# A change to a kernel

A Trainium2 kernel in Tile. Each change is traced through the code before it is run; then its result is given, and at the end why.

## The inputs

From the reference program:

~~~python
D_MODEL = 1024
BATCH = 1
SEQ = 1024
DEPTH = 1
DEC_BATCH = 1
DEC_SEQ = 32
PAST_LEN = 512
CHUNK = 64
MIX_WIDTH = D_MODEL
GLA_WIDTH = MIX_WIDTH // 2
GLA_HEADS = 4
GLA_DV = GLA_WIDTH // GLA_HEADS
GLA_DK = GLA_DV // 2
GLA_KEY_WIDTH = GLA_HEADS * GLA_DK
GLA_RANK = 16
GLA_GATE_TEMP = 16.0
GMLP_WIDTH = MIX_WIDTH - GLA_WIDTH
GMLP_GROUPS = 4
GMLP_GROUP_DIM = GMLP_WIDTH // GMLP_GROUPS
GMLP_CHUNK = 128
D_FF = 4 * D_MODEL
N_IN = 2 * GLA_KEY_WIDTH + 2 * GLA_WIDTH + GLA_RANK + 2 * GMLP_WIDTH
DN_ALPHA = (2 * DEPTH) ** 0.25
DN_BETA = (8 * DEPTH) ** -0.25
LN_EPS = 1e-5
RMS_EPS = 1e-6
kernel_name = "hybrid_gla_gmlp_streaming_encoder_step"
_first_inputs = setup_inputs
_narrow_inputs = setup_inputs
~~~

The reference program's inputs, by name, type and shape:

~~~text
x_prompt: float32 [1, 1024, 1024]
x_sample: float32 [1, 32, 1024]
state_gla: float32 [1, 1, 4, 64, 128]
c_prompt: float32 [1, 1024]
c_sample: float32 [1, 1024]
ln_in_g: float32 [1024]
ln_in_b: float32 [1024]
w_ada: float32 [1, 1024, 6144]
b_ada: float32 [1, 6144]
w_in: float32 [1, 1024, 2576]
w_gate2: float32 [1, 16, 256]
b_gate2: float32 [1, 256]
gla_norm_g: float32 [1, 128]
gmlp_ln_g: float32 [1, 512]
gmlp_ln_b: float32 [1, 512]
w_spatial: float32 [1, 4, 128, 128]
b_spatial: float32 [1, 4, 128]
w_o: float32 [1, 1024, 1024]
b_o: float32 [1, 1024]
ln1_g: float32 [1, 1024]
ln1_b: float32 [1, 1024]
w_up: float32 [1, 1024, 4096]
b_up: float32 [1, 4096]
w_down: float32 [1, 4096, 1024]
b_down: float32 [1, 1024]
ln2_g: float32 [1, 1024]
ln2_b: float32 [1, 1024]
~~~

## The kernel

This version passes the check below. Parts that the changes do not touch are left out, as marked.

~~~python
import math
from contextlib import ExitStack
import numpy as np
import concourse.bacc as _bacc
import concourse.bass as bass
import concourse.tile as tile
from concourse import mybir
from concourse.bass_utils import run_bass_kernel_spmd as _run
F32 = mybir.dt.float32
F32R = mybir.dt.float32r
U32 = mybir.dt.uint32
AF = mybir.ActivationFunctionType
ALU = mybir.AluOpType
AX = mybir.AxisListType
PSUM = bass.MemoryType.PSUM
DRAM = bass.MemoryType.DRAM
P = 128
D = 1024
T = 1056
KT = 8
ALPHA = 2.0 ** 0.25
LN_EPS = 1e-5
RMS_EPS = 1e-6
GCLAMP = -640.0
RSH = 2.0 ** -16
BLK = [(0, 384), (384, 384), (768, 288)]
WIN = [[(0, 128, 0), (128, 128, 0), (256, 128, 0)],
       [(0, 128, 0), (128, 128, 0), (256, 128, 0)],
       [(0, 128, 0), (128, 128, 0), (256, 32, 1)]]
SEG = [[(0, 384, 0)], [(0, 384, 0)], [(0, 256, 0), (256, 32, 1)]]
PV = {}
_o = 0
for _n, _w in (("c_p", 8), ("c_s", 8), ("b_ada", 48), ("ln_in_g", 8), ("ln_in_b", 8), ("b_o", 8),
               ("ln1_g", 8), ("ln1_b", 8), ("b_down", 8), ("b_up", 32), ("b_gate2", 2), ("gla_norm_g", 1)):
    PV[_n] = (_o, _w)
    _o += _w
NPV = _o
U_Q, U_K, U_R, U_ZU, U_V, U_ZV, U_O, U_UP, U_DN, U_ADA = 0, 2, 4, 8, 12, 16, 20, 28, 60, 92
NU = 92 + 48
class Order:
    def __init__(self):
        self.now = 0.0
        self.streams = []
    def add(self, gen, prio):
        s = [prio, self.now, gen, None]
        self.streams.append(s)
        self.streams.sort(key=lambda x: x[0])
        return s
    def run(self, until):
        while until in self.streams:
            best = None
            for s in self.streams:
                if s[3] is not None and not s[3]():
                    continue
                if s[1] <= self.now:
                    best = s
                    break
                if best is None or s[1] < best[1]:
                    best = s
            assert best is not None, "no stream can go on"
            self.now = max(self.now, best[1])
            best[3] = None
            try:
                r = next(best[2])
            except StopIteration:
                self.streams.remove(best)
                continue
            if callable(r):
                best[3] = r
            elif isinstance(r, float):
                best[1] = max(self.now, r)
            else:
                self.now += r[0]
                best[1] = self.now + r[1]
def cost(n):
    return max(n / 2.4, 106.0) + 2.0
def build(tc, io):
    nc = tc.nc
    V, S, G, PE, DM = nc.vector, nc.scalar, nc.gpsimd, nc.tensor, nc.sync
    order = Order()
    ctx = ExitStack()
    with ctx:
        ctx.enter_context(tc.manual_schedule(engines={mybir.EngineType.PE}))
        cst = ctx.enter_context(tc.tile_pool(name="cst", bufs=1))
        actp = ctx.enter_context(tc.tile_pool(name="actp", bufs=1))
        dram = ctx.enter_context(tc.tile_pool(name="dram", bufs=1, space=DRAM))
        sm = ctx.enter_context(tc.tile_pool(name="sm", bufs=4))
        wp = ctx.enter_context(tc.tile_pool(name="wp", bufs=1))
        cur = {}
        bufs_of = {"t1": 2, "tmp": 2}
        def mm():
            return cur["ps"].tile([P, 512], F32, tag="mm", name="mm", bufs=cur["mm"])
        pv = cst.tile([P, NPV], F32, name="pv")
        DM.dma_start(pv, io["pv"])
        ident = cst.tile([P, P], F32, name="ident")
        DM.dma_start(ident, io["ident"])
        mhalf = cst.tile([P, 1], F32, name="mhalf")
        V.memset(mhalf, -0.5)
        def col(name, k, n=1):
            o = PV[name][0]
            return pv[:, o + k:o + k + n]
        def colb(ap, w):
            return ap.rearrange("p (k o) -> p k o", o=1).to_broadcast([P, w, 2])
        def bc2(name, k=0, w=None):
            w = w or PV[name][1]
            return colb(col(name, k, w), w)
        def split(hl, st):
            S.copy(hl[:, 0], st)
            V.tensor_tensor(hl[:, 1], st, hl[:, 0].bitcast(F32), ALU.subtract)
        class Units:
            def __init__(self, us):
                self.us, self.raw, self.hl, self.i = us, [], [], 0
            def ahead(self, nl, ns):
                while len(self.raw) < min(nl, len(self.us)) or len(self.hl) < min(ns, len(self.us)):
                    if len(self.raw) - len(self.hl) < 2 and len(self.raw) < min(nl, len(self.us)):
                        st = wp.tile([P, 1024], F32, tag="wst", name="wst", bufs=2)
                        DM.dma_start(st, io["w"][self.us[len(self.raw)]])
                        self.raw.append(st)
                    else:
                        hl = wp.tile([P, 2, 1024], F32R, tag="whl", name="whl", bufs=3)
                        split(hl, self.raw[len(self.hl)])
                        self.hl.append(hl)
            def get(self, u, n=1):
                assert self.us[self.i] == u, (self.us[self.i], u)
                r0 = self.i
                self.i += n
                self.ahead(r0 + 5, r0 + 3)
                return self.hl[r0:self.i] if n > 1 else self.hl[r0]
        sc = cst.tile([P, KT, 32], F32, name="sc")
        V.memset(sc, 0.0)
        S.activation(sc[:, :, 0], col("c_p", 0, 8), AF.Silu)
        S.activation(sc[:, :, 1], col("c_s", 0, 8), AF.Silu)
        mod = cst.tile([P, 48, 2], F32, name="mod")
        def ada_half(pt, h, units):
            for k in range(KT):
                g = k % 4
                PE.matmul(pt[32 * g:32 * g + 32, 256 * h:256 * h + 256], sc[:, k],
                          units[k // 4][:, 256 * (k % 4):256 * (k % 4) + 256],
                          start=(k < 4), stop=(k >= 4), tile_position=(0, 32 * g))
        def ada_ev(pt, pool, bufs):
            ev = pool.tile([P, 512], F32, tag="ge", name="adaev", bufs=bufs)
            V.tensor_copy(ev, pt)
            return ev
        def ada_fin(ev, t0s):
            tp = mm()
            for t in range(4):
                PE.transpose(tp[:, 128 * t:128 * t + 128], ev[:, 128 * t:128 * t + 128], ident)
            tv = tp.rearrange("p (t g c) -> p t c g", t=4, g=4)
            for h, t0 in enumerate(t0s):
                dst = mod[:, t0:t0 + 2, :]
                V.tensor_reduce(dst, tv[:, 2 * h:2 * h + 2, 0:2, :], AX.X, ALU.add)
                V.tensor_tensor(dst, dst, bc2("b_ada", t0, 2), ALU.add)
        def modc(c, k=0, w=8):
            return mod[:, 8 * c + k:8 * c + k + w, :]
        def vec(name):
            return cst.tile([P, KT, 2], F32, name=name)
        def row_stats(src, n):
            st = sm.tile([P, 2, 6], F32, tag="bst", name="bst")
            for i, s_ in enumerate(src):
                V.bn_stats(st[:n, i], s_)
            mv = sm.tile([P, 2], F32, tag="mv", name="mv")
            V.bn_aggr(mv[:n], st[:n, :len(src)])
            rs = sm.tile([P, 1], F32, tag="rs", name="rs")
            G.tensor_scalar(rs[:n], mv[:n, 1:2], LN_EPS, None, ALU.add)
            G.tensor_tensor(rs[:n], rs[:n], mhalf[:n], ALU.pow)
            nb = sm.tile([P, 1], F32, tag="nb", name="nb")
            V.tensor_scalar(nb[:n], mv[:n, 0:1], rs[:n], -1.0, ALU.mult, ALU.mult)
            return rs, nb
        def turn(tiles, b, k):
            pt = mm()
            for (off, n, _), t in zip(WIN[b], tiles):
                PE.transpose(pt[:, off:off + n], t[:n, 128 * k:128 * k + 128], ident[:n, :n])
            return pt
        def split_affine(dst, pt, k, b, av, cv, tmp):
            for off, n, c in SEG[b]:
                V.tensor_scalar(tmp[:, off:off + n], pt[:, off:off + n], av[:, k, c:c + 1], cv[:, k, c:c + 1],
                                ALU.mult, ALU.add)
            for off, n, c in SEG[b]:
                S.activation(dst[:, 0, k, off:off + n], pt[:, off:off + n], AF.Identity,
                             scale=av[:, k, c:c + 1], bias=cv[:, k, c:c + 1])
            n = BLK[b][1]
            G.tensor_tensor(dst[:, 1, k, :n], tmp[:, :n], dst[:, 0, k, :n].bitcast(F32), ALU.subtract)
        PASS = ((0, 0), (0, 1), (1, 0))
        def fm_mm(pt, hl, act, n, korder, done):
            ks = list(korder)
            for i, k in enumerate(ks):
                for j, (a, b_) in enumerate(PASS):
                    PE.matmul(pt[:, :n], hl[:, a, 128 * k:128 * k + 128], act[:, b_, k, :n],
                              start=(i == 0 and j == 0), stop=(i == 7 and j == 2))
                if i % 2 == 1:
                    if i == 7:
                        done(pt)
                    yield 6 * cost(n), 0
        def fm_tile(hl, act, n, done, korder=range(KT)):
            yield from fm_mm(mm(), hl, act, n, korder, done)
        def tm_part(pt, hls, act, off, n, width, ks):
            per = 1024 // width
            for k in ks:
                hl, kk = hls[k // per], k % per
                for j, (a, b_) in enumerate(PASS):
                    PE.matmul(pt[:n, :width], act[:, a, k, off:off + n],
                              hl[:, b_, width * kk:width * kk + width],
                              start=(k == 0 and j == 0), stop=(k == 7 and j == 2))
        hT = [actp.tile([P, 2, KT, BLK[b][1]], F32R, tag=f"act{b}", name=f"hT{b}") for b in range(3)]
        mix = [None] * 3
        base = dram.tile([KT, P, T], F32, name="base")
        def proj_act(u0, ms, func, pool, tag):
            for m in ms:
                hl = wu.get(u0 + m)
                for b in range(3):
                    n = BLK[b][1]
                    def done(pt):
                        if func == AF.Gelu:
                            ge = pool.tile([P, 384], F32, tag=tag, name="gu", bufs=bufs_of[tag])
                            S.activation(ge[:, :n], pt[:, :n], func)
                            V.tensor_tensor(mix[b][:, 4 + m], mix[b][:, 4 + m], ge[:, :n], ALU.mult)
                        else:
                            S.activation(mix[b][:, m], pt[:, :n], func)
                    yield from fm_tile(hl, hT[b], n, done)
        a1, c1 = vec("a1"), vec("c1")
        ag, ab = cst.tile([P, KT], F32, name="ag"), cst.tile([P, KT], F32, name="ab")
        main_units = ([U_ZU + m for m in range(4)] + [U_R + m for m in range(4)]
# ... lines 223 to 229 left out
        with tc.tile_pool(name="pa", bufs=1, reuse_waits="tile") as pa, \
                tc.tile_pool(name="psa", bufs=1, space=PSUM, reuse_waits="tile") as psa:
            cur["ps"], cur["mm"] = psa, 8
            xs, at = {}, {}
            sent = [0.0]
            def loaded(key, nbytes):
                sent[0] = max(sent[0], order.now) + nbytes / 290.0
                at[key] = sent[0] + 3000.0
            def load_x(b, wi, t):
                off, n, _ = WIN[b][wi]
                s0 = BLK[b][0] + off
                DM.dma_start(t[:n], io["x"][s0:s0 + n])
                xs[b, wi] = t
                loaded(("x", b, wi), n * 4096)
            def x_tile():
                return pa.tile([P, D], F32, tag="x", name="x", bufs=5)
            def norm_x(b, wi):
                n, t = WIN[b][wi][1], xs[b, wi]
                rs, nb = row_stats([t[:n, 0:512], t[:n, 512:1024]], n)
                S.activation(t[:n], t[:n], AF.Identity, scale=rs[:n], bias=nb[:n])
            f0 = actp.tile([P, 3, 1024], F32, tag="fm0", name="st0")
            f1 = actp.tile([P, 3, 1024], F32, tag="fm1", name="st1")
            f2 = actp.tile([P, 2, 1024], F32, tag="fm2", name="st2")
            stage = [f0[:, i] for i in range(3)] + [f1[:, i] for i in range(3)] + [f2[:, i] for i in range(2)]
            for _ in range(3):
                t = wp.tile([P, 2, 1024], F32, tag="whl", name="wst2", bufs=3)
                stage += [t[:, 0], t[:, 1]]
            ua, zraw, zvw = [], [], []
            def load_ada(kp):
                r = []
                for i, (cb, j) in enumerate(((4 + kp, 0), (4 + kp, 1), (kp, 0), (kp, 1))):
                    if not stage:
                        f = actp.tile([P, 2, 1024], F32, tag="fm0", name="st3")
                        stage.extend([f[:, 0], f[:, 1]])
                    t = stage.pop(0)
                    DM.dma_start(t, io["w"][U_ADA + 2 * cb + j])
                    r.append(t)
                ua.append(r)
                loaded(("ada", kp), 4 * 524288)
            def load_zv(i):
                st = wp.tile([P, 1024], F32, tag="wst", name="wst", bufs=2)
                DM.dma_start(st, io["w"][U_ZV + i])
                zraw.append(st)
                loaded(("zv", i), 524288)
            load_x(0, 0, x_tile())
            load_ada(0)
            load_x(0, 1, x_tile())
            load_x(0, 2, x_tile())
            load_zv(0)
            load_ada(1)
            load_zv(1)
            load_x(1, 0, x_tile())
            load_ada(2)
            load_zv(2)
            load_x(1, 1, x_tile())
            load_ada(3)
            load_zv(3)
            wsT = pa.tile([P, 4, 128], F32, name="wsT")
            DM.dma_start(wsT, io["wsT"])
            tril = pa.tile([P, 128], F32, name="tril")
            DM.dma_start(tril, io["trilT"])
            gl_g = pa.tile([P, 512], F32, name="gl_g")
            gl_b = pa.tile([P, 512], F32, name="gl_b")
            DM.dma_start(gl_g, io["gmlp_g"].to_broadcast([P, 512]))
            DM.dma_start(gl_b, io["gmlp_b"].to_broadcast([P, 512]))
            bsp = pa.tile([P, 4, 128], F32, name="bsp")
            DM.dma_start(bsp, io["b_sp"].to_broadcast([P, 512]).rearrange("p (g i) -> p g i", g=4))
            loaded("consts", 10 * 131072)
            def x_late():
                yield lambda: adak[0] >= 3
                for a_, b_ in (((1, 2), (2, 0)), ((2, 1), (2, 2))):
                    t = wp.tile([P, 2, 1024], F32, tag="whl", name="xw", bufs=3)
                    load_x(*a_, t[:, 0])
                    load_x(*b_, t[:, 1])
            V.tensor_scalar(ag, col("ln_in_g", 0, 8), ALPHA, None, ALU.mult)
            V.tensor_scalar(ab, col("ln_in_b", 0, 8), ALPHA, None, ALU.mult)
            adak, hk, xn = [0], [0, 0, 0], {}
            def ada_first():
                for kp in range(4):
                    yield at["ada", kp]
                    pt = mm()
                    ada_half(pt, 0, ua[kp][0:2])
                    ada_half(pt, 1, ua[kp][2:4])
                    ev = ada_ev(pt, pa, 3)
                    yield 2050, 900
                    ada_fin(ev, (8 + 2 * kp, 2 * kp))
                    k = 2 * kp
                    r = slice(k, k + 2)
                    V.scalar_tensor_tensor(a1[:, r], modc(1, k, 2), 1.0, bc2("ln_in_g", k, 2), ALU.add, ALU.mult)
                    V.scalar_tensor_tensor(c1[:, r], modc(1, k, 2), 1.0, bc2("ln_in_b", k, 2), ALU.add, ALU.mult)
                    V.tensor_tensor(c1[:, r], c1[:, r], modc(0, k, 2), ALU.add)
                    yield 450, 0
                    adak[0] = kp + 1
            def x_rows():
                for b in range(3):
                    for wi in range(3):
                        yield lambda: ("x", b, wi) in at
                        yield at["x", b, wi]
                        norm_x(b, wi)
                        yield 0, 500
                        xn[b, wi] = 1
            def zv_split():
                for i in range(4):
                    yield at["zv", i]
                    hl = pa.tile([P, 2, 1024], F32R, tag="zvw", name="zvw", bufs=4)
                    split(hl, zraw[i])
                    zvw.append(hl)
                yield at["consts"]
                V.tensor_tensor(wsT, wsT, tril.rearrange("p (o i) -> p o i", o=1).to_broadcast([P, 4, 128]), ALU.mult)
            def to_h():
                for b in range(3):
                    yield lambda: all((b, wi) in xn for wi in range(3))
                    n_ = BLK[b][1]
                    if b:
                        yield 0, 2500
                    for k in range(KT):
                        yield lambda: adak[0] > k // 2
                        pt = turn([xs[b, wi] for wi in range(3)], b, k)
                        tmp = pa.tile([P, 384], F32, tag="t1", name="t1", bufs=2)
                        split_affine(hT[b], pt, k, b, a1, c1, tmp)
                        bs = pa.tile([P, 384], F32, tag="bs", name="bs", bufs=2)
                        S.activation(bs[:, :n_], pt[:, :n_], AF.Identity, scale=ag[:, k:k + 1], bias=ab[:, k:k + 1])
                        DM.dma_start(base[k, :, BLK[b][0]:BLK[b][0] + n_], bs[:, :n_])
                        yield 3 * 110, 900
                        hk[b] = k + 1
            mixed = [0]
            def mix_tiles():
                if not mixed[0]:
                    mixed[0] = 1
                    mix[:] = [actp.tile([P, KT, BLK[b][1]], F32, tag=f"fm{b}", name=f"mix{b}") for b in range(3)]
            def zv_rows(pt, b, off, n, c):
                ge = pa.tile([P, 512], F32, tag="ge", name="ge", bufs=3)
                S.activation(ge[:n], pt[:n], AF.Gelu)
                rs, nb = row_stats([ge[:n]], n)
                V.tensor_scalar(ge[:n], ge[:n], rs[:n], nb[:n], ALU.mult, ALU.add)
                G.tensor_tensor(ge[:n], ge[:n], gl_g[:n], ALU.mult)
                V.tensor_tensor(ge[:n], ge[:n], gl_b[:n], ALU.add)
                if c:
                    DM.dma_start(io["v_s"], ge[:n])
                return ge
            def zv_mix(ge, b, off, n):
                mix_tiles()
                sp = mm()
                for g in range(4):
                    PE.matmul(sp[:, 128 * g:128 * g + n], ge[:n, 128 * g:128 * g + 128], wsT[:n, g, :n],
                              start=True, stop=True)
                V.tensor_tensor(mix[b][:, 4:8, off:off + n],
                                sp.rearrange("p (g i) -> p g i", g=4)[:, :, :n], bsp[:, :, :n], ALU.add)
            spat = [0]
            def zv_tail(pt, b, wi):
                off, n, c = WIN[b][wi]
                ge = zv_rows(pt, b, off, n, c)
                yield 0, 7000
                zv_mix(ge, b, off, n)
                yield 900, 0
                spat[0] += 1
            def zv_main():
                zp = [mm() for _ in range(3)]
                for k in range(KT):
                    yield lambda: hk[0] > k and len(zvw) > k // 2
                    if k % 2 == 0:
                        yield 0, 1000
                    for wi in range(3):
                        tm_part(zp[wi], zvw, hT[0], 128 * wi, 128, 512, (k,))
                        if k == 7:
                            order.add(zv_tail(zp[wi], 0, wi), 1)
                        yield 3 * cost(512), 0
                for b in (1, 2):
                    for wi, (off, n, c) in enumerate(WIN[b]):
                        pt = mm()
                        for k in range(0, KT, 2):
                            yield lambda: hk[b] > k + 1
                            tm_part(pt, zvw, hT[b], off, n, 512, (k, k + 1))
                            if k == 6:
                                order.add(zv_tail(pt, b, wi), 1)
                            yield 6 * cost(512), 0
                yield lambda: spat[0] >= 7
                yield from proj_act(U_ZU, (0,), AF.Gelu, pa, "t1")
                yield lambda: spat[0] == 9
            def prefetch():
                yield lambda: hk[2] == 8
                wu.ahead(2, 2)
            m = order.add(zv_main(), 5)
            order.add(x_rows(), -2)
            order.add(ada_first(), -1)
            order.add(x_late(), -1)
            order.add(zv_split(), 0)
            order.add(to_h(), 2)
            order.add(prefetch(), 3)
            order.run(m)
            mix_tiles()
        with tc.tile_pool(name="pb", bufs=1, reuse_waits="tile") as pb, \
                tc.tile_pool(name="psb", bufs=1, space=PSUM, reuse_waits="tile") as psb:
            cur["ps"], cur["mm"] = psb, 4
            wgl = pb.tile([P, KT, 16], F32, name="wgl")
            wg2 = pb.tile([96, 256], F32, name="wg2")
            wgr = pb.tile([P, KT, 32], F32R, name="wgr")
            msk = pb.tile([P, 4, 32], U32, name="msk")
            ones = pb.tile([P, P], F32, name="ones")
            cb_ = pb.tile([P, 3], F32, name="cb")
            glr = pb.tile([96, 384], F32, name="glr")
            att_t = [pb.tile([P, 2, 128], F32, name=f"att{i}") for i in range(2)]
            cmp_t = [pb.tile([P, 2, 32], F32, name=f"cmp{i}") for i in range(2)]
            DM.dma_start(wgl, io["w_glr"])
            DM.dma_start(wg2, io["w_g2"])
            DM.dma_start(msk, io["msk"])
            def consts_b():
                V.tensor_copy(wgr[:, :, 0:16], wgl)
                V.tensor_tensor(wgr[:, :, 16:32], wgl, wgr[:, :, 0:16].bitcast(F32), ALU.subtract)
                G.memset(ones, 1.0)
                G.memset(cb_[:, 0:1], 1.0)
                G.memset(cb_[:, 1:2], RMS_EPS * RSH)
                G.memset(cb_[:, 2:3], 0.5 * math.log(RSH))
                for t in att_t + cmp_t:
                    G.memset(t, 0.0)
            exp_set = []
            def act(*a, **k):
                with tc.issue_after(exp_set[0]):
                    S.activation(*a, **k)
            class Pair:
                def __init__(self, p):
                    self.p = p
                    self.q, self.k, self.v, self.b, self.dd = [], [], [], [], []
                    self.st = [pb.tile([P, 128], F32, name=f"st{p}{c}") for c in range(2)]
                    DM.dma_start(self.st[1], io["state"][128 * p:128 * p + 128])
                    self.elem = 0
                    self.out = 0
                    self.normed = 0
            prs = [Pair(0), Pair(1)]
            def tmp384(name):
                return pb.tile([P, 384], F32, tag="tmp", name=name, bufs=2)
            def proj_glr():
                for b in range(3):
                    n = BLK[b][1]
                    pt = mm()
                    for k in range(KT):
                        for j in range(2):
                            PE.matmul(pt[:32, :n], wgr[:, k], hT[b][:, j, k, :n], start=(k == 0 and j == 0),
                                      stop=(k == 7 and j == 1))
                    V.tensor_copy(glr[32 * b:32 * b + 32, :n], pt[:32, :n])
                    yield 16 * cost(n), 0
            def proj_qk(pr, which):
                lst = getattr(pr, which)
                hl = wu.get((U_Q if which == "q" else U_K) + pr.p)
                for b in range(3):
                    n = BLK[b][1]
                    if pr.p and b > 0:
                        yield lambda: prs[0].elem >= 3 * b
                    def done(pt):
                        t = pb.tile([P, 384], F32, tag=which, name=which, bufs=4)
                        if which == "q":
                            S.mul(t[:, :n], pt[:, :n], 0.125)
                        else:
                            S.copy(t[:, :n], pt[:, :n])
                        lst.append(t)
                    yield from fm_tile(hl, hT[b], n, done)
            def proj_v(pr):
                hls = wu.get(U_V + 2 * pr.p, 2)
                for b in range(3):
                    for wi, (off, n, c) in enumerate(WIN[b]):
                        if pr.p:
                            yield lambda: prs[0].out > 3 * b + wi
                        pt = mm()
                        for ks in ((0, 1, 2, 3), (4, 5, 6, 7)):
                            tm_part(pt, hls, hT[b], off, n, 256, ks)
                            if ks[0]:
                                t = pb.tile([P, 256], F32, tag="v", name="v", bufs=9)
                                S.copy(t[:n], pt[:n, :256])
                                pr.v.append(t)
                            yield 12 * cost(256), 0
            def gate(pr):
                p = pr.p
                for b in range(3):
                    n = BLK[b][1]
                    yield lambda: prs[0].elem + prs[1].elem >= 3 * (3 * p + b - 1)
                    pt = mm()
                    r = slice(32 * b, 32 * b + 32)
                    PE.matmul(pt[:, :n], wg2[r, 128 * p:128 * p + 128], glr[r, :n], start=True, stop=True,
                              tile_position=(32 * b, 0))
                    e = tmp384("e")
                    bg = col("b_gate2", p)
                    S.activation(e[:, :n], pt[:, :n], AF.Abs, bias=bg)
                    act(e[:, :n], e[:, :n], AF.Exp, scale=-1.0)
                    act(e[:, :n], e[:, :n], AF.Ln, bias=cb_[:, 0:1])
                    g = tmp384("g")
                    V.tensor_scalar(g[:, :n], pt[:, :n], bg, 0.0, ALU.add, ALU.min)
                    V.tensor_tensor(g[:, :n], g[:, :n], e[:, :n], ALU.subtract)
                    bb = pb.tile([P, 384], F32, tag="b", name="b", bufs=4)
                    for off, w, _ in WIN[b]:
                        V.tensor_tensor_scan(bb[:, off:off + w], ones[:, :w], g[:, off:off + w], 0.0, ALU.mult, ALU.add)
                    dd = pb.tile([P, 2, 384], F32, tag="dd", name="dd", bufs=2)
# ... lines 521 to 527 left out
                    G.tensor_scalar(dd[:, 1, :n], dd[:, 0, :n], -1.0, None, ALU.mult)
                    pr.b.append(bb)
                    pr.dd.append(dd)
                    yield 4 * cost(n), 0
            R16 = 1.0 / 16.0
            LV = (64, 32, 16, 8, 4)
            def elem(pr, b, wi):
                off, w, _ = WIN[b][wi]
                cs = slice(off, off + w)
                q, k, bb, dd = pr.q[b][:, cs], pr.k[b][:, cs], pr.b[b][:, cs], pr.dd[b][:, :, cs]
                l0 = 0 if w == 128 else 2
                z = pb.tile([P, 5, 128], F32, tag="z", name="z", bufs=2)
                x = pb.tile([P, 4, 128], F32, tag="xx", name="xx", bufs=2)
                el = pb.tile([P, 1], F32, tag="el", name="el", bufs=2)
                last = bb[:, w - 1:w]
                G.tensor_tensor(x[:, 2, :w], last.to_broadcast([P, w]), bb, ALU.subtract)
                zs = [z[:, i, :w].rearrange("p (n h s) -> p n h s", h=2, s=LV[i]) for i in range(5) if i >= l0]
                hv = lambda t, s: t.rearrange("p (n h s) -> p n h s", h=2, s=s)
                for i in range(l0, 5):
                    s = LV[i]
                    zz, bv, nn = zs[i - l0], hv(bb, s), w // (2 * s)
                    pvt = bv[:, :, 0, s - 1:s].to_broadcast([P, nn, s])
                    G.tensor_tensor(zz[:, :, 1], bv[:, :, 1], pvt, ALU.subtract)
                    G.tensor_tensor(zz[:, :, 0], pvt, bv[:, :, 0], ALU.subtract)
                act(x[:, 0:2, :w], dd, AF.Exp, scale=R16)
                act(x[:, 2, :w], x[:, 2, :w], AF.Exp, scale=R16)
                act(x[:, 3, :w], bb, AF.Exp, scale=R16)
                act(el, last, AF.Exp, scale=R16)
                act(z[:, l0:5, :w], z[:, l0:5, :w], AF.Exp, scale=R16)
                V.tensor_tensor(x[:, 0, :w], x[:, 0, :w], q, ALU.mult)
                V.tensor_tensor(x[:, 1, :w], x[:, 1, :w], k, ALU.mult)
# ... lines 559 to 565 left out
                pr.elem += 1
                return z, x, el
            wcount = [0]
            def gram(pr, b, wi, zx):
# ... lines 570 to 574 left out
                gt = psb.tile([P, 2, 512], F32, tag="g", name="gt", bufs=1)
                for hd in range(2):
                    r = slice(64 * hd, 64 * hd + 64)
                    for li in range(4):
                        kz, qz = (z[:, li + 2], z[:, li + 2]) if li < 3 else (x[:, 1], x[:, 0])
                        for g in range(w // 32):
                            cs = slice(32 * g, 32 * g + 32)
                            PE.matmul(gt[32 * g:32 * g + 32, hd, 32 * li:32 * li + 32], kz[r, cs], qz[r, cs],
                                      start=True, stop=True, tile_position=(64 * hd, 32 * g))
                    if w == 128:
                        PE.matmul(gt[0:64, hd, 128:192], z[r, 0, 0:64], z[r, 0, 64:128],
                                  start=True, stop=True, tile_position=(64 * hd, 0))
                        for g in range(2):
                            o2 = 64 * g
                            PE.matmul(gt[o2:o2 + 32, hd, 192:224], z[r, 1, o2:o2 + 32], z[r, 1, o2 + 32:o2 + 64],
                                      start=True, stop=True, tile_position=(64 * hd, o2))
                kt = mm()
                PE.transpose(kt[:w, :128], x[:, 2, :w], ident)
                ks = pb.tile([P, 128], F32, tag="ks", name="ks", bufs=2)
                S.copy(ks[:w], kt[:w, :128])
                for li in range(4):
                    V.copy_predicated(cmp[:w], msk[:w, li:li + 1, :].to_broadcast([w, 2, 32]),
                                      gt[:w, :, 32 * li:32 * li + 32])
                if w == 128:
# ... lines 599 to 602 left out
                for g in range(w // 32):
                    V.tensor_copy(att[32 * g:32 * g + 32, :, 32 * g:32 * g + 32], cmp[32 * g:32 * g + 32])
                return att, ks
            def outp(pr, b, wi, zx, ak, o):
                off, w, c = WIN[b][wi]
# ... lines 608 to 610 left out
                st = pr.st[c]
                first = (c == 0 and b == 0 and wi == 0)
                ds = mm()
                for hd in range(2):
                    PE.matmul(ds[64 * hd:64 * hd + 64, :128], ks[:w, 64 * hd:64 * hd + 64],
                              vt[:w, 128 * hd:128 * hd + 128], start=True, stop=True, tile_position=(0, 64 * hd))
                for hd in range(2):
                    ov = o[hd][:, off:off + w]
                    r = slice(64 * hd, 64 * hd + 64)
                    if not first:
                        PE.matmul(ov, st[r], x[r, 3, :w], start=True, stop=False, tile_position=(64 * hd, 0))
# ... lines 622 to 624 left out
                else:
                    V.scalar_tensor_tensor(st, st, el, ds[:, :128], ALU.mult, ALU.add)
                if c == 1 or (b == 2 and wi == 1):
                    DM.dma_start(io["st_s" if c else "st_p"][128 * pr.p:128 * pr.p + 128], st)
                pr.out += 1
            def gla_norm(pr, b, obs):
                n = BLK[b][1]
                sqs = []
                for hd in range(2):
                    sq = pb.tile([P, 384], F32, tag="sq", name="sq", bufs=3)
                    S.activation(sq[:, :n], obs[hd][:, :n], AF.Square)
                    sqs.append(sq)
                yield 0, 1500
                for hd in range(2):
                    ob, sq = obs[hd], sqs[hd]
                    ms = mm()
                    PE.matmul(ms[:, :n], ones, sq[:, :n], start=True, stop=True)
                    act(sq[:, :n], ms[:, :n], AF.Ln, scale=RSH / 128, bias=cb_[:, 1:2])
                    act(sq[:, :n], sq[:, :n], AF.Exp, scale=-0.5, bias=cb_[:, 2:3])
                    mx = mix[b][:, 2 * pr.p + hd]
                    nw = pb.tile([P, 384], F32, tag="sq", name="nw", bufs=3)
# ... lines 646 to 650 left out
                    V.scalar_tensor_tensor(mx, ob[:, :n], col("gla_norm_g", 0), mx, ALU.mult, ALU.mult)
                    yield 4 * cost(n), 0
                yield 0, 2000
                pr.normed += 1
            def gla(pr):
                nxt = None
                for b in range(3):
                    o = [psb.tile([P, 512], F32, tag="o", name="o", bufs=2) for _ in range(2)]
                    for wi in range(3):
# ... lines 660 to 673 left out
                        if wi == 2:
                            n = BLK[b][1]
                            obs = []
                            for hd in range(2):
                                ob = pb.tile([P, 384], F32, tag="ob", name="ob", bufs=2)
# ... lines 679 to 684 left out
            def ada_stream():
                for i in range(8):
                    cb = (8, 10, 16, 18, 12, 14, 20, 22)[i]
                    pt = mm()
                    for h in range(2):
                        us = []
                        for j in range(2):
                            t = pb.tile([P, 1024], F32, tag="wad", name="wad", bufs=2)
# ... lines 693 to 704 left out
            ag1 = cst.tile([P, KT], F32, name="ag1")
            def mod_vectors():
                V.tensor_scalar(G1, modc(2), 1.0, None, ALU.add)
                V.tensor_tensor(gb1, G1, bc2("b_o"), ALU.mult)
                V.scalar_tensor_tensor(a2, modc(4), 1.0, bc2("ln1_g"), ALU.add, ALU.mult)
                V.scalar_tensor_tensor(c2, modc(4), 1.0, bc2("ln1_b"), ALU.add, ALU.mult)
                V.tensor_tensor(c2, c2, modc(3), ALU.add)
                V.tensor_scalar(G2, modc(5), 1.0, None, ALU.add)
                V.tensor_tensor(c3, G2, bc2("b_down"), ALU.mult)
                V.scalar_tensor_tensor(c3, bc2("ln1_b"), ALPHA, c3, ALU.mult, ALU.add)
                V.tensor_scalar(ag1, col("ln1_g", 0, 8), ALPHA, None, ALU.mult)
            mhl, y = [None] * 3, [None] * 3
            KO = (4, 5, 6, 7, 0, 1, 2, 3)
            def mix_split(b):
                yield lambda: prs[1].normed > b
                t = actp.tile([P, 2, KT, BLK[b][1]], F32R, tag=f"act{b}", name=f"mhl{b}")
                for k in KO:
                    S.copy(t[:, 0, k], mix[b][:, k])
                    V.tensor_tensor(t[:, 1, k], mix[b][:, k], t[:, 0, k].bitcast(F32), ALU.subtract)
                    yield 0, 500
                mhl[b] = t
                y[b] = actp.tile([P, KT, BLK[b][1]], F32, tag=f"fm{b}", name=f"y{b}")
            def out_proj(b, pool):
                yield lambda: mhl[b] is not None
                s0, n = BLK[b]
                for m in range(KT):
                    hl = wu.get(U_O + m)
                    bt = pool.tile([P, 384], F32, tag="tmp", name="bt", bufs=bufs_of["tmp"])
                    DM.dma_start(bt[:, :n], base[m, :, s0:s0 + n])
                    def done(pt):
                        for off, w, c in SEG[b]:
                            S.activation(y[b][:, m, off:off + w], pt[:, off:off + w], AF.Identity,
                                         scale=G1[:, m, c:c + 1], bias=gb1[:, m, c:c + 1])
                        G.tensor_tensor(y[b][:, m], y[b][:, m], bt[:, :n], ALU.add)
# ... lines 739 to 764 left out
        with tc.tile_pool(name="pd", bufs=1, reuse_waits="tile") as pd, \
                tc.tile_pool(name="psd", bufs=1, space=PSUM, reuse_waits="tile") as psd:
# ... lines 767 to 769 left out
            def to_rows(src, off, n):
                pts = []
                for hf in range(2):
                    pt = mm()
                    for kk in range(4):
                        PE.transpose(pt[:n, 128 * kk:128 * kk + 128], src[:, 4 * hf + kk, off:off + n], ident)
                    pts.append(pt)
                rs, nb = row_stats([pt[:n] for pt in pts], n)
                t = pd.tile([P, D], F32, tag="row", name="row", bufs=4)
                for hf in range(2):
                    S.activation(t[:n, 512 * hf:512 * hf + 512], pts[hf][:n], AF.Identity, scale=rs[:n], bias=nb[:n])
                return t
            def norm1(b):
# ... lines 783 to 787 left out
                h2b = actp.tile([P, 2, KT, BLK[b][1]], F32R, tag=f"act{b}", name=f"h2{b}")
                accb = actp.tile([P, KT, BLK[b][1]], F32, tag=f"fm{b}", name=f"acc{b}")
                for k in range(KT):
                    pt = turn(tl, b, k)
                    tmp = pd.tile([P, 384], F32, tag="tmp", name="t2", bufs=3)
# ... lines 793 to 799 left out
            def up_tile(hl, m, f, b):
                s0, n = BLK[b]
                def done(pt):
                    t = pd.tile([P, 384], F32, tag="tmp", name="rl", bufs=3)
                    S.activation(t[:, :n], pt[:, :n], AF.Relu, bias=col("b_up", m))
                    V.tensor_tensor(t[:, :n], t[:, :n], t[:, :n], ALU.mult)
                    S.copy(f[:, 0, s0:s0 + n], t[:, :n])
                    V.tensor_tensor(f[:, 1, s0:s0 + n], t[:, :n], f[:, 0, s0:s0 + n].bitcast(F32), ALU.subtract)
                yield lambda: h2[b] is not None
                yield from fm_tile(hl, h2[b], n, done)
            def new_f():
                return pd.tile([P, 2, T], F32R, tag="f", name="f", bufs=6)
            def up(m, fs):
                hl = wu.get(U_UP + m)
                f = new_f()
                for b in range(3):
                    yield from up_tile(hl, m, f, b)
                fs.append(f)
            def down(g, dp, fs, bs):
                hl = wu.get(U_DN + 4 * g + dp)
                for b in bs:
# ... lines 821 to 834 left out
            def norm2(b):
                for off, n, c in WIN[b]:
                    t = to_rows(acc[b], off, n)
                    V.tensor_tensor(t[:n], t[:n], rows["g"][:n], ALU.mult)
                    G.tensor_tensor(t[:n], t[:n], rows["b"][:n], ALU.add)
                    s0 = BLK[b][0] + off
                    DM.dma_start(io["y_s"] if c else io["y_p"][s0:s0 + n], t[:n])
                    yield 900, 1000
            def main_d():
# ... lines 844 to 858 left out
                for g in range(7):
# ... lines 860 to 867 left out
                    if g == 5:
                        for n in "gb":
                            rows[n] = pd.tile([P, D], F32, tag="row", name="l2" + n, bufs=4)
# ... lines 871 to 879 left out
def _np(a):
    return np.asarray(a)
# ... lines 882 to 884 left out
    def fm(w):
        m = w.shape[1] // 128
        return w.reshape(8, 128, m, 128).transpose(2, 1, 0, 3).reshape(m, 128, 1024)
    def tm(w, width):
        j, per = w.shape[1] // width, 1024 // width
        return w.reshape(8 // per, per, 128, j, width).transpose(3, 0, 2, 1, 4).reshape(-1, 128, 1024)
# ... lines 891 to 895 left out
def _pv(i):
    cols = []
    for n, (_, w) in PV.items():
        a = _np(i[{"c_p": "c_prompt", "c_s": "c_sample"}.get(n, n)]).reshape(w, 128)
        cols.append(a.T)
    return np.ascontiguousarray(np.concatenate(cols, 1))
def _masks():
    j = np.arange(128)[:, None] % 32
    t = np.arange(32)[None, :]
    m = np.zeros((128, 4, 32), np.uint32)
    for li, s in enumerate((16, 8, 4)):
        m[:, li] = (j // (2 * s) == t // (2 * s)) & (j % (2 * s) < s) & (t % (2 * s) >= s)
    m[:, 3] = (j // 4 == t // 4) & (j <= t)
    return m
def kernel(**i):
# ... lines 911 to 932 left out
    io, arrays = {}, {}
    for n, a in ins.items():
        arrays[f"in_{n}_dram"] = a
        io[n] = nc.dram_tensor(f"in_{n}_dram", a.shape, mybir.dt.from_np(a.dtype), kind="ExternalInput").ap()
    for k, (n, s) in enumerate(outs.items()):
        io[n] = nc.dram_tensor(f"out_{k}_dram", s, F32, kind="ExternalOutput").ap()
# ... lines 939 to 945 left out
~~~

## The check

Each version is built for the chip and then run in the instruction-level simulator with its race detector on. The run must end, and the outputs must be finite and agree with the reference within bounds. A version can fail by a data race, a semaphore race, a deadlock, NaN or inf, wrong values, a read of memory that it has not written, or a refusal by the build. The simulator fills memory that was never written with NaN and refuses most reads of bytes that still belong to an earlier tile. Tile gives a tile its slot at its first write; tiles of one tag take their slots in the order in which the code first writes them, while other ready work may be reordered; a deadlock over slots is found when the kernel is built. The race detector takes semaphore waits and drains, with what follows from them, as order. Queue order serves between TensorE's matmuls and transposes, except in the row-tile case below; on another engine it does not order a compute instruction's write after an earlier compute instruction's read, whatever the distance. It also counts as data races, when nothing orders them, two engines on one PSUM bank and 32-partition quadrant, reads included; two matmuls from different row tiles of one tiling mode into one bank and quadrant; and two Pool instructions in which different Q7 cores both read or both write the same 16 partitions, the cores being counted from each operand's start partition. A wait on an engine's compute instruction covers its earlier compute instructions. Most reads of SBUF or PSUM bytes last written under another tensor's name are refused, padding included.

## Change 1, to the kernel above

~~~diff
--- before.py
+++ after.py
@@ -271,87 +271,67 @@
                 DM.dma_start(st, io["w"][U_ZV + i])
                 zraw.append(st)
                 loaded(("zv", i), 524288)
-            load_x(0, 0, x_tile())
+            for wi in range(3):
+                load_x(0, wi, x_tile())
             load_ada(0)
-            load_x(0, 1, x_tile())
-            load_x(0, 2, x_tile())
             load_zv(0)
             load_ada(1)
             load_zv(1)
+            load_ada(2)
             load_x(1, 0, x_tile())
-            load_ada(2)
             load_zv(2)
+            load_ada(3)
             load_x(1, 1, x_tile())
-            load_ada(3)
             load_zv(3)
             wsT = pa.tile([P, 4, 128], F32, name="wsT")
-            DM.dma_start(wsT, io["wsT"])
             tril = pa.tile([P, 128], F32, name="tril")
-            DM.dma_start(tril, io["trilT"])
             gl_g = pa.tile([P, 512], F32, name="gl_g")
             gl_b = pa.tile([P, 512], F32, name="gl_b")
-            DM.dma_start(gl_g, io["gmlp_g"].to_broadcast([P, 512]))
-            DM.dma_start(gl_b, io["gmlp_b"].to_broadcast([P, 512]))
             bsp = pa.tile([P, 4, 128], F32, name="bsp")
-            DM.dma_start(bsp, io["b_sp"].to_broadcast([P, 512]).rearrange("p (g i) -> p g i", g=4))
-            loaded("consts", 10 * 131072)
-            def x_late():
-                yield lambda: adak[0] >= 3
-                for a_, b_ in (((1, 2), (2, 0)), ((2, 1), (2, 2))):
+            def load_late():
+                for i, (a_, b_) in enumerate((((1, 2), (2, 0)), ((2, 1), (2, 2)))):
                     t = wp.tile([P, 2, 1024], F32, tag="whl", name="xw", bufs=3)
                     load_x(*a_, t[:, 0])
+                    if i == 0:
+                        DM.dma_start(gl_g, io["gmlp_g"].to_broadcast([P, 512]))
+                        DM.dma_start(gl_b, io["gmlp_b"].to_broadcast([P, 512]))
+                        DM.dma_start(wsT, io["wsT"])
+                        DM.dma_start(tril, io["trilT"])
+                        DM.dma_start(bsp, io["b_sp"].to_broadcast([P, 512]).rearrange("p (g i) -> p g i", g=4))
                     load_x(*b_, t[:, 1])
             V.tensor_scalar(ag, col("ln_in_g", 0, 8), ALPHA, None, ALU.mult)
             V.tensor_scalar(ab, col("ln_in_b", 0, 8), ALPHA, None, ALU.mult)
-            adak, hk, xn = [0], [0, 0, 0], {}
-            def ada_first():
-                for kp in range(4):
-                    yield at["ada", kp]
-                    pt = mm()
-                    ada_half(pt, 0, ua[kp][0:2])
-                    ada_half(pt, 1, ua[kp][2:4])
-                    ev = ada_ev(pt, pa, 3)
-                    yield 2050, 900
-                    ada_fin(ev, (8 + 2 * kp, 2 * kp))
-                    k = 2 * kp
-                    r = slice(k, k + 2)
-                    V.scalar_tensor_tensor(a1[:, r], modc(1, k, 2), 1.0, bc2("ln_in_g", k, 2), ALU.add, ALU.mult)
-                    V.scalar_tensor_tensor(c1[:, r], modc(1, k, 2), 1.0, bc2("ln_in_b", k, 2), ALU.add, ALU.mult)
-                    V.tensor_tensor(c1[:, r], c1[:, r], modc(0, k, 2), ALU.add)
-                    yield 450, 0
-                    adak[0] = kp + 1
-            def x_rows():
-                for b in range(3):
-                    for wi in range(3):
-                        yield lambda: ("x", b, wi) in at
-                        yield at["x", b, wi]
-                        norm_x(b, wi)
-                        yield 0, 500
-                        xn[b, wi] = 1
-            def zv_split():
-                for i in range(4):
-                    yield at["zv", i]
-                    hl = pa.tile([P, 2, 1024], F32R, tag="zvw", name="zvw", bufs=4)
-                    split(hl, zraw[i])
-                    zvw.append(hl)
-                yield at["consts"]
-                V.tensor_tensor(wsT, wsT, tril.rearrange("p (o i) -> p o i", o=1).to_broadcast([P, 4, 128]), ALU.mult)
-            def to_h():
-                for b in range(3):
-                    yield lambda: all((b, wi) in xn for wi in range(3))
-                    n_ = BLK[b][1]
-                    if b:
-                        yield 0, 2500
-                    for k in range(KT):
-                        yield lambda: adak[0] > k // 2
-                        pt = turn([xs[b, wi] for wi in range(3)], b, k)
-                        tmp = pa.tile([P, 384], F32, tag="t1", name="t1", bufs=2)
-                        split_affine(hT[b], pt, k, b, a1, c1, tmp)
-                        bs = pa.tile([P, 384], F32, tag="bs", name="bs", bufs=2)
-                        S.activation(bs[:, :n_], pt[:, :n_], AF.Identity, scale=ag[:, k:k + 1], bias=ab[:, k:k + 1])
-                        DM.dma_start(base[k, :, BLK[b][0]:BLK[b][0] + n_], bs[:, :n_])
-                        yield 3 * 110, 900
-                        hk[b] = k + 1
+            hk = [0, 0, 0]
+            def ada_first(kp):
+                pt = mm()
+                ada_half(pt, 0, ua[kp][0:2])
+                ada_half(pt, 1, ua[kp][2:4])
+                return ada_ev(pt, pa, 3)
+            def ada_first2(kp, ev):
+                ada_fin(ev, (8 + 2 * kp, 2 * kp))
+                k = 2 * kp
+                r = slice(k, k + 2)
+                V.scalar_tensor_tensor(a1[:, r], modc(1, k, 2), 1.0, bc2("ln_in_g", k, 2), ALU.add, ALU.mult)
+                V.scalar_tensor_tensor(c1[:, r], modc(1, k, 2), 1.0, bc2("ln_in_b", k, 2), ALU.add, ALU.mult)
+                V.tensor_tensor(c1[:, r], c1[:, r], modc(0, k, 2), ALU.add)
+            def split_zv(i):
+                hl = pa.tile([P, 2, 1024], F32R, tag="zvw", name="zvw", bufs=4)
+                split(hl, zraw[i])
+                zvw.append(hl)
+            def turn_x(b, k):
+                return turn([xs[b, wi] for wi in range(3)], b, k)
+            def to_h(b, k, pt):
+                n_ = BLK[b][1]
+                tmp = pa.tile([P, 384], F32, tag="t1", name="t1", bufs=2)
+                split_affine(hT[b], pt, k, b, a1, c1, tmp)
+                bs = pa.tile([P, 384], F32, tag="bs", name="bs", bufs=2)
+                S.activation(bs[:, :n_], pt[:, :n_], AF.Identity, scale=ag[:, k:k + 1], bias=ab[:, k:k + 1])
+                DM.dma_start(base[k, :, BLK[b][0]:BLK[b][0] + n_], bs[:, :n_])
+            def to_h_stream(b):
+                for k in range(KT):
+                    to_h(b, k, turn_x(b, k))
+                    yield 3 * 110, 900
+                    hk[b] = k + 1
             mixed = [0]
             def mix_tiles():
                 if not mixed[0]:
@@ -385,17 +365,45 @@
                 spat[0] += 1
             def zv_main():
                 zp = [mm() for _ in range(3)]
-                for k in range(KT):
-                    yield lambda: hk[0] > k and len(zvw) > k // 2
-                    if k % 2 == 0:
-                        yield 0, 1000
-                    for wi in range(3):
+                def zv0(k, wis=range(3)):
+                    for wi in wis:
                         tm_part(zp[wi], zvw, hT[0], 128 * wi, 128, 512, (k,))
-                        if k == 7:
-                            order.add(zv_tail(zp[wi], 0, wi), 1)
-                        yield 3 * cost(512), 0
+                for wi in range(3):
+                    norm_x(0, wi)
+                ev = ada_first(0)
+                pts = [turn_x(0, k) for k in range(2)]
+                split_zv(0)
+                ada_first2(0, ev)
+                to_h(0, 0, pts[0])
+                to_h(0, 1, pts[1])
+                for kp in range(1, 4):
+                    ev = ada_first(kp)
+                    split_zv(kp)
+                    zv0(2 * kp - 2)
+                    ada_first2(kp, ev)
+                    if kp == 3:
+                        load_late()
+                    for k in (2 * kp, 2 * kp + 1):
+                        to_h(0, k, turn_x(0, k))
+                    zv0(2 * kp - 1)
+                    if kp > 1:
+                        norm_x(1, kp - 2)
+                norm_x(1, 2)
+                V.tensor_tensor(wsT, wsT, tril.rearrange("p (o i) -> p o i", o=1).to_broadcast([P, 4, 128]), ALU.mult)
+                zv0(6)
+                order.now = 45000.0
+                order.add(to_h_stream(1), 2)
+                for wi in range(3):
+                    zv0(7, (wi,))
+                    order.add(zv_tail(zp[wi], 0, wi), 1)
+                    yield 3 * cost(512), 0
                 for b in (1, 2):
+                    if b == 1:
+                        for wi in range(3):
+                            norm_x(2, wi)
                     for wi, (off, n, c) in enumerate(WIN[b]):
+                        if b == 1 and wi == 1:
+                            order.add(to_h_stream(2), 2)
                         pt = mm()
                         for k in range(0, KT, 2):
                             yield lambda: hk[b] > k + 1
@@ -410,11 +418,6 @@
                 yield lambda: hk[2] == 8
                 wu.ahead(2, 2)
             m = order.add(zv_main(), 5)
-            order.add(x_rows(), -2)
-            order.add(ada_first(), -1)
-            order.add(x_late(), -1)
-            order.add(zv_split(), 0)
-            order.add(to_h(), 2)
             order.add(prefetch(), 3)
             order.run(m)
             mix_tiles()
~~~

### Trace

1. The hunks in order.
   - Load prologue: the three block 0 x rows go first, and `load_ada(2)`/`load_ada(3)` move ahead of `load_x(1, 0)`/`load_x(1, 1)`. Tags `x` (5), `wst` (2), `whl` (3), `fm0`–`fm2`.
   - Constant loads (`wsT`, `tril`, `gl_g`, `gl_b`, `bsp`) move into `load_late`, between two loads into `xw` tiles of tag `whl`.
   - `ada_first`, `x_rows`, `zv_split` and `to_h` lose their stream form and become plain functions plus `to_h_stream(b)`. Tags `mm`, `ge`, `t1`, `bs`, `zvw`.
   - `zv_main` now emits all of block 0 in a fixed order, sets `order.now = 45000.0`, and adds the `to_h` streams itself.
   - Five `order.add` lines are removed.

2. Removed waits. The gates `adak`, `xn`, `at[...]`, `hk[0] > k` and `len(zvw) > k // 2` only steered emission order. Semaphores come from Tile's dependency tracking over emitted accesses, so each gate must be replaced by program order. Remaining uses: `prefetch` and `zv_main` (`hk[b] > k + 1`) read `hk`, still defined as `hk = [0, 0, 0]`. No printed line uses `adak` or `xn` after the change. `at` is still filled by `loaded` and read by nobody.

3. Write before read in block 0. `zv0(k)` reads `zvw[k // 2]`, since `per = 1024 // 512 = 2`, and `hT[0][:, :, k]`.
   - kp=1: `split_zv(1)`, then `zv0(0)`, which needs `zvw[0]` and `to_h(0,0)`; both were emitted in the prologue. Turns 2 and 3 follow, then `zv0(1)`.
   - kp=2: `zv0(2)` uses `zvw[1]` and `to_h(0,2)` from kp=1. `zv0(3)` follows.
   - kp=3: `zv0(4)`, then `to_h(0,6)` and `to_h(0,7)`, then `zv0(5)`. Afterwards come `zv0(6)` and `zv0(7)` with `zvw[3]`.
   Every k from 0 to 7 occurs once per window, with `start` at k=0 and `stop` at k=7. `to_h(0, k)` reads `a1[:, k]` and `c1[:, k]`, written by `ada_first2(k // 2)`, which always precedes it. Each read here follows its writer.

4. Do the x rows and constants exist before use? `norm_x(0, *)` opens `zv_main`. `norm_x(1,0)` and `norm_x(1,1)` fall at the ends of kp=2 and kp=3, and use tiles loaded at the top. `norm_x(1,2)` follows kp=3, where `load_late()` set `xs[1,2]`. `norm_x(2, *)` is emitted before window 0 of b=1, and `to_h_stream(2)` is added only at `wi == 1`. `to_h_stream(1)` is added after all three b=1 norms. The `wsT` product stands after `load_late`. `gl_g`, `gl_b` and `bsp` are read only in `zv_tail`, later still. No unwritten read remains.

5. Slots of `whl` and `fm0`. `stage` holds 3+3+2 entries plus 6 halves. `load_ada(0)` takes f0[0..2] and f1[0]; `load_ada(1)` takes f1[1], f1[2] and f2[0..1]; `load_ada(2)` takes the four halves of whl tiles 0 and 1; `load_ada(3)` takes whl tile 2 and two halves of `st3`. `st3` waits for f0, read by `ada_first(0)`. The first `xw` waits for whl tile 0, read by `ada_first(2)`, emitted at kp=2, one trip before `load_late`. `xw` tile 1 waits on the same reads of tile 1. First-write order is wst2 three times, then xw twice, then `wu`'s tiles.

6. Can the sync queue block in a circle? Its order is x00–x02, ada0, zv0, ada1, zv1, ada2, x10, zv2, ada3, x11, zv3, base stores 0–5, load_late, base stores 6 and 7.
   - zv2 waits for `split_zv(0)` (wst, 2 slots), which needs only zv0, in front of it.
   - ada3 waits for the `ada_first(0)` matmuls, needing ada0 and `sc`.
   - zv3 waits for `split_zv(1)`. In code order ScalarE meets first `to_h(0,0)` and `to_h(0,1)`, whose `bs` tiles take the two fresh slots, so neither needs a store behind zv3. `to_h(0,2)` does need base store 0, and it is emitted after `split_zv(1)`.
   - load_late waits for `ada_first(2)` on TensorE, preceded there by `zv0(1)`, which uses `to_h(0,1)` and `zvw[0]`. Turns 2 and 3 need old `mm` banks only.
   The chain is acyclic. Other ready work may be reordered, but it still follows these dependencies.

7. PSUM slots, 8 of `mm`. First writes are ada0, turn 0, turn 1, tp0, ada1, zp0–zp2: eight. tp1 needs one back, and ada0's is released by `ada_ev(0)`, emitted long before. From then on the three zp tiles hold three slots and five circulate. One kp trip uses ada, tp, turn, turn, each evacuated by code emitted before the next trip. `zp = [mm() for ...]` takes no slot until `zv0(0)` writes it. zp0 is released by the Gelu of its tail. This closes.

8. Tag `ge`, 3 slots: could a fourth `zv_rows` wait on a `zv_mix` emitted after it? The ev tiles die at `ada_fin`, before any tail. Block 0 tails emit their rows around 45.6, 46.3 and 46.9 µs of the order clock, somewhat later with `to_h` steps between, and mix 7 µs on at priority 1. The first b=1 tail needs `hk[1] == 8`. `to_h_stream(1)` spends 330 + 900 per k, about 9.8 µs from 45, so it lands near 55, after the three mixes. Later windows cost 24 × 215 ns, about 5.2 µs each against the 7 µs delay, so roughly two tails overlap. Three slots suffice.

9. The Order machine. At the first `run`, `prefetch` (priority 3) parks on `hk[2] == 8`; `zv_main` then runs to its first yield, adding streams as it goes. Its times start at `order.now = 45000.0`, and `add` uses that value. `to_h_stream` always yields tuples, so some stream is runnable while main waits on `hk[b] > k + 1`. For k=6 that needs 8, set when the stream resumes after its last yield. The assertion "no stream can go on" does not fire. The nine `zv_tail` streams bring `spat` to 9 as before. `prefetch` writes `whl` only after `hk[2] == 8`, once the turns reading `xw` are emitted.

10. `mix` tiles of `fm0` to `fm2` are first written in `zv_mix`, after the ada reads of f0, f1, f2 and `st3`. `ada_half` keeps its column tiles in separate quadrants, with row position 0. No operand shape, dtype or engine is new, and pool sizes are unchanged.

11. Later phases (main_b, main_d and others partly left out) are added with the current `order.now`; the printed lines use no absolute times there. The emission shift leaves their gates intact.

12. Weighing. The riskiest new access is the `xw` load in `load_late`, which takes a `whl` slot in the middle of the sync queue. It is closed by `ada_first(2)` standing a trip earlier. The next is zv3 ahead of the base stores, closed by `split_zv(kp)` preceding `to_h(0, 2)`. No fault was found, so the forecast is that it passes; the residual risk is a slot deadlock.

Verdict before the run: it passes the check (chance of passing: 85 in 100).

### Result

The version passed the check.

## Why change 1 passed

A near version read memory that it had not written, or went out of bounds:

~~~text
RuntimeError: Attempt to read data for sbuf tensor a1_86 (id: 14) accessed memory that's uninitialized
~~~

From that version to this one:

~~~diff
--- before.py
+++ after.py
@@ -319,7 +319,8 @@
                 split(hl, zraw[i])
                 zvw.append(hl)
-            def to_h(b, k):
+            def turn_x(b, k):
+                return turn([xs[b, wi] for wi in range(3)], b, k)
+            def to_h(b, k, pt):
                 n_ = BLK[b][1]
-                pt = turn([xs[b, wi] for wi in range(3)], b, k)
                 tmp = pa.tile([P, 384], F32, tag="t1", name="t1", bufs=2)
                 split_affine(hT[b], pt, k, b, a1, c1, tmp)
@@ -329,5 +330,5 @@
             def to_h_stream(b):
                 for k in range(KT):
-                    to_h(b, k)
+                    to_h(b, k, turn_x(b, k))
                     yield 3 * 110, 900
                     hk[b] = k + 1
@@ -371,8 +372,9 @@
                     norm_x(0, wi)
                 ev = ada_first(0)
-                to_h(0, 0)
+                pts = [turn_x(0, k) for k in range(2)]
                 split_zv(0)
                 ada_first2(0, ev)
-                to_h(0, 1)
+                to_h(0, 0, pts[0])
+                to_h(0, 1, pts[1])
                 for kp in range(1, 4):
                     ev = ada_first(kp)
@@ -382,7 +384,7 @@
                     if kp == 3:
                         load_late()
-                    to_h(0, 2 * kp)
+                    for k in (2 * kp, 2 * kp + 1):
+                        to_h(0, k, turn_x(0, k))
                     zv0(2 * kp - 1)
-                    to_h(0, 2 * kp + 1)
                     if kp > 1:
                         norm_x(1, kp - 2)
~~~

The deciding rule is in the code: `a1[:, k]` and `c1[:, k]` must be written by `ada_first2(k // 2, ...)` before `to_h(0, k, ...)` passes them to `split_affine`. The check's refusal of unwritten bytes enforces it.

The removed stream form guarded this with `yield lambda: adak[0] > k // 2`. The new code has only statement order, because dependency tracking cannot tie a read to a writer emitted later.

The near version called `to_h(0, 0)` between `ada_first(0)` and `ada_first2(0, ev)`. Its `to_h` did both the transposes and `split_affine`, so `av[:, k, c:c + 1]` was read with nothing in `a1`. The message names `a1_86` as uninitialized, which fits that call. It does not name the instruction, but the first `to_h(0, 0)` is the only printed call ahead of its writer.

The passing version splits the function. `pts = [turn_x(0, k) for k in range(2)]` needs only the normalised x rows and may run early; `to_h(0, 0, pts[0])` now stands after `ada_first2(0, ev)`. For kp = 1 to 3, `ada_first2(kp, ev)` precedes `to_h` of 2·kp and 2·kp+1, and blocks 1 and 2 start after all four.

On a chip. No chip run of this version is shown, and a pass in the simulator leaves that open.

The trace in hindsight. Step 3 decided it: "`ada_first2(k // 2)`, which always precedes it" is exactly the order that the near version broke at k = 0. Steps 6, 7 and 8 on the sync queue, the eight `mm` slots and the three `ge` slots recount correctly, and the pass settles for this build the slot deadlock that step 12 left as a residual risk. Step 12 ranked the `xw` load as riskiest, although the near version broke at the `a1` read that step 3 had closed. Step 11 rested partly on left-out lines of the later phases, and said so.

To carry over. When gated generator streams are flattened into straight-line emission, list what each removed gate guaranteed and check that, in the new statement order, every vector's writer is emitted before its first reader, the first trip included.
